# A change to a kernel

A Trainium2 kernel in raw Bass. Each change is traced through the code before it is run; then its result is given, and at the end why.

## The inputs

From the reference program:

~~~python
D_MODEL = 1024
BATCH = 1
SEQ = 256
DEPTH = 1
DEC_BATCH = 8
DEC_SEQ = 8
PAST_LEN = 2048
PAGE_SIZE = 128
W_LRU = D_MODEL
N_LRU_BLOCKS = 8
LRU_BLOCK = W_LRU // N_LRU_BLOCKS
CONV_WIDTH = 4
LRU_C = 8.0
RWKV_HEAD = 64
N_RWKV_HEADS = D_MODEL // RWKV_HEAD
W_RWKV = N_RWKV_HEADS * RWKV_HEAD
LORA_W = 64
LORA_A = 64
LORA_G = 160
RWKV_COLS = 3 * W_RWKV + LORA_W + LORA_A + LORA_G
GN_EPS = 64e-5
IN_COLS = 2 * W_LRU + RWKV_COLS + 2 * D_MODEL
N_GROUPS = 4
EXPERTS_PER_GROUP = 8
N_EXPERTS = N_GROUPS * EXPERTS_PER_GROUP
D_EXPERT = 256
TOP_K_INNER = 2
NORM_EPS = 1e-6
kernel_name = 'hawk_rwkv7_hier_moe_step'
~~~

The reference program's inputs, by name, type and shape:

~~~text
x_prompt: float32 [1, 256, 1024]
x_sample: float32 [8, 8, 1024]
state_conv: float32 [1, 8, 3, 1024]
state_lru: float32 [1, 8, 1024]
state_shift: float32 [1, 8, 3360]
state_wkv: float32 [1, 8, 16, 64, 64]
norm1: float32 [1, 1024]
w_in: float32 [1, 1024, 7456]
conv_w: float32 [1, 4, 1024]
conv_b: float32 [1, 1024]
lru_wx: float32 [1, 8, 128, 128]
lru_bx: float32 [1, 1024]
lru_wa: float32 [1, 8, 128, 128]
lru_ba: float32 [1, 1024]
lru_a_param: float32 [1, 1024]
rwkv_mu: float32 [1, 3360]
rwkv_w0: float32 [1, 1024]
rwkv_w2: float32 [1, 64, 1024]
rwkv_a0: float32 [1, 1024]
rwkv_a2: float32 [1, 64, 1024]
rwkv_g2: float32 [1, 160, 1024]
rwkv_k_k: float32 [1, 1024]
rwkv_k_a: float32 [1, 1024]
rwkv_r_k: float32 [1, 16, 64]
rwkv_ln_w: float32 [1, 1024]
rwkv_ln_b: float32 [1, 1024]
w_out: float32 [1, 1024, 1024]
norm2: float32 [1, 1024]
router_group: float32 [1, 1024, 4]
router_group_b: float32 [1, 4]
router_expert: float32 [1, 1024, 32]
router_expert_b: float32 [1, 32]
exp_gate: float32 [1, 32, 1024, 256]
exp_up: float32 [1, 32, 1024, 256]
exp_down: float32 [1, 32, 256, 1024]
final_norm: float32 [1024]
~~~

## The kernel

This version passes the check below. Parts that the changes do not touch are left out, as marked.

~~~python
from contextlib import ExitStack
import concourse.bass as bass
from concourse import mybir
F32 = mybir.dt.float32
I32 = mybir.dt.int32
U32 = mybir.dt.uint32
ALU = mybir.AluOpType
ACT = mybir.ActivationFunctionType
AX = mybir.AxisListType
P = 128
D = 1024
KC = D // P
# ... lines 13 to 22 left out
RWKV = 3 * D + 64 + 64 + 160
# ... lines 24 to 28 left out
CAP = 64
# ... lines 30 to 33 left out
COL = {"lx": 0, "ly": D, "r": 2 * D, "k": 3 * D, "v": 4 * D, "gl": 2 * D + RWKV, "gr": 3 * D + RWKV}
# ... lines 35 to 40 left out
        self.order, self.before = order, [x[1] for x in before]
# ... lines 42 to 60 left out
for _n, _w in (("ident", 128), ("misc", 4), ("blk", 128), ("blkmean", 128), ("maskp", 128), ("masks", 128), ("lev", 6 * 64),
# ... lines 62 to 67 left out
def make_consts():
# ... lines 69 to 74 left out
    put("ident", (r == q) * 1.0)
# ... lines 76 to 121 left out
def hawk_rwkv7_moe(nc, a, o):
    ctx = ExitStack()
    with ctx:
# ... lines 125 to 127 left out
        def S(name):
            if name not in sems:
                sems[name] = ctx.enter_context(nc.semaphore("s_" + name))
            return sems[name]
        bank = [ctx.enter_context(nc.psum_tensor(f"bank{j}", [P, 512], F32)) for j in range(8)]
# ... lines 133 to 135 left out
        ident, blk = C("ident"), C("blk")
# ... lines 137 to 160 left out
        scratch2 = sb("scratch2", [P, 3 * D])
        xt = scratch2[:, :].rearrange("p (t d) -> p t d", t=3)
        scratch = sb("scratch", [P, 4096])
        xn = scratch[:, 0:3 * D].rearrange("p (t d) -> p t d", t=3)
        strows = scratch[0:32, 3 * D:4 * D]
# ... lines 166 to 175 left out
        at = [0]
# ... lines 177 to 216 left out
        def stacked(n, rows=slice(0, P), swap=0):
# ... lines 218 to 237 left out
        def diag(e, h):
            return slice(64 * e + BLK * h, 64 * e + BLK * h + BLK)
        def cols5(h):
            return slice(BLK * h, BLK * h + BLK)
        def at64(e):
            return slice(64 * e, 64 * e + 64)
        def place(u, e):
            return (at64(e), slice(256, N)) if u == 4 else (at64(u % 2), slice(CH * (2 * (u // 2) + e), CH * (2 * (u // 2) + e) + CH))
# ... lines 246 to 252 left out
        rowst = sb("rowst", [P, 12])
# ... lines 254 to 256 left out
        wo = [wall[:, j * D:j * D + D] for j in range(7)] + [vecs[:, 8192:8192 + D]]
        x1 = wkv[:, 0:3 * D].rearrange("p (t d) -> p t d", t=3)
        xn2 = wkv[:, 3 * D:6 * D].rearrange("p (t d) -> p t d", t=3)
        x1h, xn2h = x1[:, 2, 0:512], xn2[:, 2, 0:512]
        ONE_HOT, ON_CHIP = 2, 2
        disp = wkv[:, 2560:2560 + 3 * ONE_HOT * CAP].rearrange("p (t e s) -> p t e s", t=3, e=ONE_HOT)
        fnh = scratch3[:, D:D + 512]
# ... lines 264 to 266 left out
        wdn = [scratch2[:, 0:2048], wall[:, 4096:6144], wkv[:, 3 * D:3 * D + 2048], xflat[:, 0:2048], None]
        dn_parts = {4: [wkv[:, 5 * D:6 * D], mflat[:, 2048:2560], xflat[:, 2048:2560]],
                    5: [wall[:, 6144:7168], wkv[:, 2560:3072], wkv[:, 6144:6656]]}
        def down(b, j, d):
            if b == RING:
                return once_dn[2 * j + d]
            if b < 4:
                return wdn[b][:, D * j + 512 * d:D * j + 512 * d + 512]
# ... lines 275 to 295 left out
        xg = [mflat[:, D * j:D * j + D] for j in range(2)]
        xg01 = mflat[:, 0:D]
# ... lines 298 to 300 left out
        ya = [wall[:, 0:3 * D].rearrange("p (t d) -> p t d", t=3), scratch[:, 0:3 * D].rearrange("p (t d) -> p t d", t=3)]
# ... lines 302 to 305 left out
        fnb = consts[:, CONST["blk"][0] + 640:CONST["blk"][0] + 640 + D]
# ... lines 307 to 330 left out
        xn2d = nc.dram_tensor("xn2d", (N, D), F32, kind="Internal").ap()
        ybuf = nc.dram_tensor("ybuf", (2 * QROWS, D), F32, kind="Internal").ap()
# ... lines 333 to 359 left out
        def _(sp):
# ... lines 361 to 363 left out
            sp.dma_start(wbuf["lx"][:], w_in[:, :, 5 * D:5 * D + 128]).then_inc(S("w_lx"), 16)
            sp.dma_start(wbuf["ly"][:], w_in[:, :, 5 * D + 128:5 * D + 256]).then_inc(S("w_ly"), 16)
# ... lines 366 to 368 left out
            sp.dma_start(wbuf["gl"][:, :, 0:32], w_in[:, :, 5 * D + 256:5 * D + 288]).then_inc(S("w_gl"), 16)
# ... lines 370 to 373 left out
            def next_loads(i, p):
                if i is not None:
                    free(i, "za")
                for dst, src in small:
                    sp.dma_start(dst, src[:, bass.ds(p * P, P)]).then_inc(S("w2a2_in"), 16)
# ... lines 379 to 390 left out
            def own_loads(i, first):
                for n in ["ly", "gl", "gr"]:
# ... lines 393 to 396 left out
                    if n == "ly":
                        if not first:
                            sp.wait_ge(S("s0t"), i)
                        for h in range(2):
                            for x in range(2):
                                src = heads[h, x, :, :, bass.ds(i, 1), :].rearrange("v b q k -> v b (q k)")
                                sp.dma_start(s0raw[at64(x), :, HEAD * h:HEAD * h + HEAD], src).then_inc(S("s0_in"), 16)
# ... lines 404 to 406 left out
                for dst, src in lora:
                    src = src[:, bass.ds(i * P, P)]
                    sp.dma_start(dst, src).then_inc(S("g2_in"), 16)
# ... lines 410 to 421 left out
            def load_gu(b, e):
                for g, name in enumerate(("exp_gate", "exp_up")):
                    if b < 5:
                        sp.dma_start(wgu[b][:, g].rearrange("p k f -> p (k f)"), gu_src(name, e)).then_inc(S(f"ewg{b}"), 16)
                    else:
                        for x in range(2):
                            sp.dma_start(shared[x][:, D * g:D * g + D], gu_src(name, e)[:, D * x:D * x + D]).then_inc(S("ewg5"), 16)
# ... lines 429 to 441 left out
            sp.dma_start(x1[:, 0:2, :], a["x_prompt"][0].rearrange("(t p) d -> p t d", p=P)).then_inc(S("x1_in"), 16)
            for h in range(2):
                c = slice(512 * h, 512 * h + 512)
                sp.dma_start(x1h[at64(h), :], a["x_sample"].rearrange("b t d -> (b t) d")[:, c]).then_inc(S("x1_in"), 16)
            def load_dn(b, e, parts=(0, 1, 2)):
                if b < 4:
                    sp.dma_start(wdn[b].rearrange("p (j d) -> p j d", j=2), dn_src(e)).then_inc(S(f"ewd{b}"), 16)
                else:
                    for x in parts:
                        t, (j, c0, c1) = dn_parts[b][x], ((0, 0, D), (1, 0, 512), (1, 512, D))[x]
# ... lines 452 to 468 left out
            sp.wait_ge(S("lg_ps"), 2)
# ... lines 470 to 472 left out
            sp.wait_ge(S("rows_ps"), 2)
# ... lines 474 to 506 left out
            for q in range(2):
                for t in range(2):
                    sp.dma_start(ya[q][:, t, :], ybuf[QROWS * q + t * P:QROWS * q + t * P + P, :]).then_inc(S(f"ya{q}{t}"), 16)
                for h in range(2):
                    src = ybuf[QROWS * q + NPROMPT:QROWS * q + N, 512 * h:512 * h + 512]
                    sp.dma_start(ya[q][at64(h), 2, 0:512], src).then_inc(S(f"ya{q}2"), 16)
            for t in range(2):
                sp.wait_ge(S("y_fin"), t + 1)
                sp.dma_start(o["y_p"][0, t * P:t * P + P, :], x1[:, t, :]).then_inc(S("stored"), 16)
            sp.wait_ge(S("y_fin"), 3)
            for h in range(2):
                sp.dma_start(o["y_s"].rearrange("b t d -> (b t) d")[:, 512 * h:512 * h + 512], x1h[at64(h), :]).then_inc(S("stored"), 16)
            sp.wait_ge(S("stored"), 128)
        @block.gpsimd
        def _(pool):
# ... lines 522 to 531 left out
            for q in range(2):
                for j in range(N // 64):
                    pool.dma_start(ybuf[QROWS * q + 64 * j:QROWS * q + 64 * j + 64, :].rearrange("r (n c) -> r n c", c=64),
                                   ident[0:64, None, 64:128].broadcast_to([64, D // 64, 64])).then_inc(S("pool_dma"), 16)
# ... lines 536 to 579 left out
        def _(pe):
            mm, tr = nc.tensor.matmul, nc.tensor.transpose
# ... lines 582 to 584 left out
            tr(bank[0][:, 0:128], vrows[:], ident).then_inc(S("vecT"), 1)
# ... lines 586 to 595 left out
            def states():
                pe.wait_ge(S("st_in"), 16 * 7)
                for c in range(KC):
                    tr(bank[2][:, 32 * c:32 * c + 32], strows[:, c * P:c * P + P], ident[0:32, 0:32])
                for c in range(NMU):
                    w = min(P, RWKV - c * P)
                    tr(bank[1][0:w, 8 * c:8 * c + 8], shrows[:, c * P:c * P + w], ident[0:8, 0:8])
                tr(bank[2][:, 256:256 + NMU + KC], murows[0:NMU + KC, :], ident[0:NMU + KC, 0:NMU + KC]).then_inc(S("vecT"), 1)
# ... lines 604 to 612 left out
            def unread(b, n):
                for _ in range(n):
                    mm(b, ident, ident[:, None, :].broadcast_to([P, b.shape[1] // P, P]), start=True, stop=True)
# ... lines 616 to 623 left out
            def proj(L, i, name, p, k0=0, k1=KC, needs=None):
                if k0 == 0:
                    room(L, i, name)
                    pe.wait_ge(S("w_" + name), p * 16 + (32 if name in ("lx", "ly", "gl") else 16))
                for k in range(k0, k1):
                    if needs and k == k1 - 1:
                        needs()
                    q = mm(tpbank(L, name), wbuf[name][:, k, :], xnT[:, k, :], start=(k == 0), stop=(k == KC - 1))
                if k1 == KC:
# ... lines 633 to 645 left out
            def turn(i, first, last):
# ... lines 647 to 665 left out
                for j in range(2):
# ... lines 667 to 670 left out
                    for e in range(2):
                        tr(b[:, 128 * e:128 * e + 128], stacked(2 * j + e), ident)
                    tr(b[:, 384:512], vm[:, 128 - c0:256 - c0], ident)
                    tr(b[:, 256:384], ar[:, 0, c0:c0 + 128], ident).then_inc(S("tm_ps"), 1)
                def samples():
                    pe.wait_ge(S("am"), i * 3 + 3)
                    for h in range(2):
                        unit = ident[:, at64(h)]
                        mm(bank[7][at64(h), 64 * h:64 * h + 64], bs, unit, start=True, stop=True)
                        mm(bank[7][at64(1 - h), 64 * h:64 * h + 64], ks, unit, start=True, stop=True)
                        mm(bank[7][at64(h), 128:192], ar[:, 0, 256:N], unit, start=True, stop=True)
                        q = mm(bank[7][at64(1 - h), 192:256], vm[:, 256:N], unit, start=True, stop=True)
                    q.then_inc(S("tm_ps"), 1)
                    pe.wait_ge(S("s0_in"), i * 64 + 64)
                    for b in range(4):
                        q = tr(bank[4][:, 128 * b:128 * b + 128], s0raw[:, b, :], ident)
# ... lines 687 to 697 left out
                def rows(g):
                    room(L, i, f"rows{g}")
                    for c in range(*ROWS[g]):
                        w, at = min(P, RWKV - c * P), P * (c - ROWS[g][0])
                        q = tr(bank[L.bank(f"rows{g}")][0:9, at:at + w], lastP[0:w, c, :], ident[0:w, 0:w])
# ... lines 703 to 734 left out
                for u in range(5):
                    for e in range(2):
                        q = mm(bank[5][at64(e), 64 * u:64 * u + 64], am[at64(1 - e), u, e, 0, :], UV[at64(1 - e), UVs(u, e), :],
# ... lines 738 to 770 left out
                def gate(k0, k1, needs=None):
                    for k in range(k0, k1):
                        if needs and k == k1 - 1:
                            needs()
                        q = mm(tpbank(L, "gr"), wbuf["gr"][:, k, :], xnT[:, k, :], start=(k == 0), stop=(k == KC - 1))
                    if k1 == KC:
# ... lines 777 to 781 left out
                for u in range(5):
                    for e in range(2):
                        b = bank[6][at64(e), 64 * u:64 * u + 64] if u < 4 else bank[7][at64(e), 256:N]
                        q = mm(b, Yd[at64(e), u, e, :], AK[at64(e), u, :], start=(u % 4 == 0), stop=False,
                               skip_group_check=True)
# ... lines 787 to 789 left out
                for h in range(2):
                    mm(bank[4][at64(h), 256:N], TA(4)[at64(h), :], Yd[at64(h), 4, h, :], start=True, stop=True)
                for u in range(4):
                    j, h = u // 2, u % 2
                    q = mm(bank[4][at64(h), 128 * j:128 * j + 128], TA(u), Yd[:, u].rearrange("p e c -> p (e c)"), start=True, stop=True)
                q.then_inc(S("pu_ps"), 1)
                def from_state(c):
                    cols = slice(CH * c, CH * c + CH)
# ... lines 798 to 800 left out
                    mm(bank[6][:, 128 * (c // 2):128 * (c // 2) + 128], pt[:, w:w + 2 * CH], St, start=False, stop=True,
                       skip_group_check=True).then_inc(S("u_ps"), 1)
                    mm(bank[5][:, 128 * c:128 * c + 128], ident, St, start=True, stop=False, skip_group_check=True)
                    mm(bank[3][:, cols], St, ar[:, 1, cols], start=(c == 1), stop=False, skip_group_check=True)
                def to_state(c):
# ... lines 806 to 808 left out
                    mm(bank[5][:, 128 * c:128 * c + 128], TM[:, 384 * j + 128 * e:384 * j + 128 * e + 128],
                       UV[:, n:n + 2, :].rearrange("p h v -> p (h v)"), start=(c == 0), stop=True, skip_group_check=True)                        .then_inc(S("st_ps"), 1)
                def inside(c):
                    j, e = c // 2, c % 2
                    for h in range(2):
                        mm(bank[3][at64(h), CH * c:CH * c + CH], UV[:, UVs(2 * j + h, e), :], am[:, 2 * j + h, e, 1, :], start=False, stop=True,
                           skip_group_check=True)
# ... lines 816 to 821 left out
                for c in range(1, NCH):
# ... lines 823 to 826 left out
                    if c == 1:
# ... lines 828 to 830 left out
                        for h in range(2):
                            q = mm(bank[7][at64(h), 256:N], ysm[:, 1].rearrange("p b t -> p (b t)"), ident[:, at64(h)],
                                   start=False, stop=True, skip_group_check=True)
# ... lines 834 to 837 left out
                for h in range(2):
                    q = mm(bank[3][at64(h), 256:N], UV[:, 8 + h, :], am[:, 4, h, 1, :], start=False, stop=True, skip_group_check=True)
                q.then_inc(S("y_ps"), 1)
                def lx(k0, k1):
                    for k in range(k0, k1):
# ... lines 843 to 849 left out
                for h in range(2):
                    q = mm(bank[2][at64(h), :], BK(4, h), uex[:, h].rearrange("p b v -> p (b v)"), start=True, stop=True)
# ... lines 852 to 857 left out
                tr(bank[4][:, 0:128], Sst[:, NCH - 1, :], ident)
                pe.wait_ge(S("supd"), i + 1)
                for b in range(4):
                    q = tr(bank[7][:, 128 * b:128 * b + 128], s1T[:, 2 * b:2 * b + 2, :].rearrange("p b v -> p (b v)"), ident)
# ... lines 862 to 864 left out
            def sample(b, i):
                for h in range(2):
                    c = slice(64 * h, 64 * h + 64)
                    q = mm(bank[7][c, 16 * b:16 * b + 16], s0T[c, b, :], ar_pt[c, :, TB * b:TB * b + TB],
                           start=False, stop=True, skip_group_check=True)
# ... lines 870 to 881 left out
            def out(t, k0, k1):
                t0, n = TILES[t]
                for k in range(k0, k1):
                    if t == 0:
                        if k == 7:
                            pe.wait_ge(S("wo_in"), 16)
                        else:
                            n_in = PAIRS + (2 if list(COL)[k] in ("lx", "ly", "gl") else 1)
                            pe.wait_ge(S("w_" + list(COL)[k]), 16 * n_in)
                        if k >= KC - 2:
                            pe.wait_ge(S("merged"), k + 1)
                    for h in range(2):
                        b = ob[2 * t + h][0:n] if t < 2 else ob[4][64 * h:64 * h + 64]
                        q = mm(b, merged[:, k, t0:t0 + n], wo[k][:, 512 * h:512 * h + 512], start=(k == 0), stop=(k == KC - 1))
                if k1 == KC or t == 2:
                    q.then_inc(S("wo_ps"), 1)
            def x2(t):
                n = TILES[t][1]
                pe.wait_ge(S("x1r"), t + 1)
                if t == 2:
                    pe.wait_ge(S("xn2T"), 3)
                    for c in range(4):
                        q = tr(bank[7][:, c * P:c * P + P], x1h[:, c * P:c * P + P], ident)
                    q.then_inc(S("x2T_ps"), 1)
                    return
                for j in range(2):
                    if t:
                        pe.wait_ge(S("xn2T"), 2 * t + j - 1)
                    for c in range(4):
                        d = (4 * j + c) * P
                        q = tr(bank[0 if j else 7][:, c * P:c * P + n], x1[0:n, t, d:d + P], ident[0:n, 0:n])
                    q.then_inc(S("x2T_ps"), 1)
            def both_halves(n_sq):
                pe.wait_ge(S("sumsq"), n_sq)
                for h in range(2):
                    q = mm(bank[1][at64(h), 0:1], C("i64"), rowst[:, 2:3], start=True, stop=True)
                q.then_inc(S("sum2"), 1)
            ob = [bank[j] for j in (0, 3, 4, 6, 2)]
            pe.wait_ge(S("sout"), PAIRS)
            out(0, 0, KC)
            for c in range(KC):
# ... lines 923 to 932 stand in the diff
            x2(0)
            out(2, 0, 4)
            x2(1)
            pe.wait_ge(S("rowP_c"), 1)
# ... lines 937 to 944 stand in the diff
            pe.wait_ge(S("Mk"), 1)
            ones, tri = C("ones"), C("tri")
            mm(bank[6][:, 0:64], tri, Mk[:, 0:2, :], start=True, stop=False, skip_group_check=True)
            for h in range(2):
                mm(bank[6][at64(h), 64:96], tri[0:64, 0:64], Mk[0:64, 2, :], start=False, stop=False, skip_group_check=True)
            mm(bank[6][:, 32:128], ones, Mk[:, 0, None, :].broadcast_to([P, 3, NE]), start=False, stop=False, skip_group_check=True)
            mm(bank[6][:, 64:128], ones, Mk[:, 1, None, :].broadcast_to([P, 2, NE]), start=False, stop=False, skip_group_check=True)
# ... lines 952 to 966 stand in the diff
                pe.wait_ge(S("hot"), 1)
                for c in range(6):
                    n = TILES[c % 3][1]
                    for x in range(2):
                        q = mm(bank[1][at64(x), 0:NE + NOV], cell[0:n, c, :], which[0:n, c, :], start=(c == 0), stop=(c == 5),
                               skip_group_check=True)
                q.then_inc(S("idx_ps"), 1)
            def T(b, src, top):
                r = at64(1 if top else 0)
                for k in range(KC):
                    q = tr(b[:, CAP * k:CAP * k + CAP], src[:, k:D:KC], ident[r, r])
                return q
            def GU(b, xT, w, e=None):
                for k in range(KC):
                    if e is not None and k % 4 == 0:
                        pe.wait_ge(S("gT"), e // 2 * 2 + 1 + k // 4)
                    for f in range(2):
                        q = mm(b[64 * f:64 * f + 64, 0:256], xT[:, k, :], gate_up(w, k)[:, :, 128 * f:128 * f + 128],
                               start=(k == 0), stop=(k == KC - 1))
                return q
            def DN(b, w):
                for j in range(2):
                    for d in range(2):
                        q = mm(b[64 * d:64 * d + 64, :], hT[:, 64 * j:64 * j + 64], down(w, j, d), start=(j == 0), stop=(j == 1))
                return q
            def landed(e, what):
                if e == RING:
                    pe.wait_ge(S("ew6"), 16 * 8)
                else:
                    pe.wait_ge(S(f"ew{what}{buf(e)}"), signals(buf(e), what) * use(e))
            def up(e):
                landed(e, "g")
                if e >= 2:
                    pe.wait_ge(S("h"), e - 1)
                GU(bank[2 + e % 2], xgT[:, e % 2], buf(e), e).then_inc(S("gu"), 1)
            def turn_rows(p):
                pe.wait_ge(S(f"xg{p % 2}"), 16 * ((p + 1) // 2))
                for k in range(KC):
                    c = P * (k % 4)
                    q = tr(bank[k // 4][:, c:c + P], xg[p % 2][:, k:D:KC], ident)
                    if k % 4 == 3:
                        q.then_inc(S("gT_ps"), 1)
            def turn_h(e):
                pe.wait_ge(S("h"), e + 1)
                tr(bank[4][:, 0:128], hh, ident).then_inc(S("hT_ps"), 1)
# ... lines 1012 to 1017 left out
            def slot_rows(part):
                if part == 0:
                    pe.wait_ge(S("dup"), 1)
                    for t in range(2):
                        for x in range(ON_CHIP):
                            q = tr(bank[5][:, 256 * t + 128 * x:256 * t + 128 * x + 128], dup[:, t, x, :], ident)
                else:
                    pe.wait_ge(S("late"), 1)
                    for x in range(ON_CHIP):
                        q = tr(bank[5][:, 64 * x:64 * x + 64], dup[0:64, 2, x, :], ident[0:64, 0:64])
                q.then_inc(S("late_ps"), 1)
            def final_gains(part):
                if part:
                    pe.wait_ge(S("late"), 3)
                for c in range(4):
                    r = NMU + KC + 4 * part + c
                    q = mm(bank[5][:, P * c:P * c + P], ident[0:NROWS, r:r + 1].broadcast_to([NROWS, P]), murows[:], start=True, stop=True)
                q.then_inc(S("late_ps"), 1)
            def hot_out(x):
                pe.wait_ge(S("ye"), NE - ON_CHIP + 1 + x)
                for t in range(3):
                    for d in range(2):
                        b = fb[2 * t + d][:] if t < 2 else fb[4][at64(d), :]
                        q = mm(b, slotT[t][at64(d), x, :], ye[at64(d), x, :], start=(x == 0), stop=(x == 1 and t < 2), skip_group_check=True)
# ... lines 1042 to 1072 left out
            with pe.If(n_ov > 0):
                with pe.Fori(0, NOV) as j:
                    pe.wait_ge(S("xg0"), j * 16 + 16 * (NE // 4))
                    pe.wait_ge(S("ye"), j + NE)
                    mm(bank[6][:, 0:128], ident, ident, start=True, stop=True)
# ... lines 1078 to 1081 left out
                    mm(bank[6][:, 0:128], ident, ident, start=True, stop=True)
                    GU(bank[3], xgT[:, 0], 0).then_inc(S("gu"), 1)
                    pe.wait_ge(S("h"), j + (NE + 1))
                    tr(bank[3][:, 256:384], hh, ident).then_inc(S("hT_ps"), 1)
                    pe.wait_ge(S("hT"), j + (NE + 1))
                    mm(bank[6][:, 0:128], ident, ident, start=True, stop=True)
                    DN(bank[6], 0).then_inc(S("dn"), 1)
            for q in range(2):
                pe.wait_ge(S(f"ya{q}2"), 32)
                last = mm(fb[4][:], gate2[q][:], ya[q][:, 2, 0:512], start=False, stop=(q == 1), skip_group_check=True)
# ... lines 1092 to 1094 left out
        def _(act):
# ... lines 1096 to 1106 left out
            for t, (_, n) in enumerate(TILES):
                act.wait_ge(S(f"x_in{t}"), 16)
                A(xn[0:n, t, :], xt[0:n, t, :], ACT.Square, accum_out=rowst[0:n, t:t + 1]).then_inc(S("sumsq"), 1)
                act.wait_ge(S("sumsq"), t + 1)
                A(rowst[0:n, 3 + t:4 + t], rowst[0:n, t:t + 1], ACT.Sqrt, bias=misc[0:n, 2:3], scale=1.0 / D).then_inc(S("rms"), 1)
# ... lines 1112 to 1114 left out
            A(lst[:, 1, :], lst[:, 0, :], ACT.Exp, scale=-1.0).then_inc(S("lsa"), 1)
            act.wait_ge(S("lsa"), 2)
            A(lst[:, 2, :], lst[:, 1, :], ACT.Ln, bias=misc[:, 3:4]).then_inc(S("lsa"), 1)
            for j, (n, w) in enumerate((("r", 128), ("k", 128), ("v", 32))):
                act.wait_ge(S("pre_mm"), j + 1)
                act.wait_ge(S("zeroed"), 3)
                A(pad1[n][0:w, 1:257], bank[5 + j][0:w, 0:256], ACT.Copy)
                A(seq(pad1[n], 257, 1, 1, 9)[0:w], s88(bank[5 + j][0:w, 256:N]), ACT.Copy).then_inc(S("pre_c"), 1)
            act.wait_ge(S("pre_mix"), 1)
            A(lw[0:64, 0, :], lw[0:64, 0, :], ACT.Tanh)
            A(lw[:, 1, :], lw[:, 1, :], ACT.Tanh, scale=0.5)
            A(lw[0:32, 2, :], lw[0:32, 2, :], ACT.Tanh, scale=0.5).then_inc(S("lwt"), 1)
            def evac_pad(L, i, name, buf, pad):
                tp_ready(act, L, i, name)
                A(buf[:, pad:pad + 256], tpbank(L, name)[:, 0:256], ACT.Copy)
                A(seq(buf, pad + 256, pad, pad, pad + TB), s88(tpbank(L, name)[:, 256:N]), ACT.Copy).then_inc(S("taken_a"), 1)
# ... lines 1131 to 1133 left out
            def decay(L, i, p):
                act.wait_ge(S("cum"), p + 1)
                A(rD[:], wsh[:], ACT.Exp, scale=0.5 * E_M05)
                A(dec[:], wsh[:], ACT.Exp, scale=-0.5 * E_M05)
                A(ex[:, 0:256].rearrange("p (u c) -> p u c", c=CH)[:, :, 1:CH], wsh[:, 0:256].rearrange("p (u c) -> p u c", c=CH)[:, :, 0:CH - 1],
                  ACT.Exp, scale=-0.5 * E_M05)
                A(s88(ex[:, 256:N])[:, :, 1:TB], s88(wsh[:, 256:N])[:, :, 0:TB - 1], ACT.Exp, scale=-0.5 * E_M05).then_inc(S("dec"), 1)
            def rate_in(L, i, p):
# ... lines 1142 to 1144 left out
                A(tw[:], tpbank(L, "zw"), ACT.Tanh, bias=half[:, bass.ds(p, 1)], scale=0.5).then_inc(S("taken_a"), 1)
            def rate(L, i, p):
                tp_ready(act, L, i, "za")
                A(ta[:], tpbank(L, "za"), ACT.Tanh, bias=half[:, bass.ds(p + 8, 1)], scale=0.5).then_inc(S("taken_a"), 1)
            def key(p):
                act.wait_ge(S("mixed"), p * 3 + 5)
                A(kk2[:], km[:], ACT.Square, scale=vT[:, bass.ds(p + VEC["k_k"], 1)]).then_inc(S("kk2"), 1)
            def rows(L, i, g):
                c0, w = P * ROWS[g][0], min(P * ROWS[g][1], RWKV) - P * ROWS[g][0]
                tp_ready(act, L, i, f"rows{g}")
                dst = rowP[0][:, c0:c0 + w] if g < 5 else rowP[1][:, c0 - NROW0:c0 - NROW0 + w]
                A(dst, bank[L.bank(f"rows{g}")][0:9, 0:w], ACT.Copy).then_inc(S("taken_a"), 1)
# ... lines 1157 to 1159 left out
            def turn(i, first, last):
# ... lines 1161 to 1165 left out
                A(ysb[:], tpbank(L, "ly"), ACT.Copy).then_inc(S("taken_a"), 1)
# ... lines 1167 to 1169 left out
                for j in range(2):
                    if j:
                        tp_ready(act, L, i, "bon")
                        A(bsum, tpbank(L, "bon"), ACT.Copy).then_inc(S("taken_a"), 1)
                    b = bank[5 + j]
                    act.wait_ge(S("tm_ps"), i * 3 + (j + 1))
                    A(TM[:, 384 * j:384 * j + 384], b[:, 0:384], ACT.Copy)
                    for e in range(2):
                        q = A(UV[at64(1 - e), 4 * j + 2 * e:4 * j + 2 * e + 2, :],
                              b[at64(1 - e), 384:512].rearrange("p (h v) -> p h v", h=2), ACT.Copy)
                    q.then_inc(S("tm"), 1)
                act.wait_ge(S("tm_ps"), i * 3 + 3)
                A(TM[:, 768:960], bank[7][:, 0:192], ACT.Copy)
                for h in range(2):
                    q = A(UV[at64(1 - h), 8 + h, :], bank[7][at64(1 - h), 192:256], ACT.Copy)
                q.then_inc(S("tm"), 1)
                act.wait_ge(S("s0t"), i + 1)
                A(s0T[:], bank[4][:].rearrange("p (b v) -> p b v", b=NB), ACT.Copy).then_inc(S("s0c"), 1)
                act.wait_ge(S("akv"), i + 1)
                A(AK[:], bank[5][:, 0:N].rearrange("p (u c) -> p u c", u=5), ACT.Copy).then_inc(S("akv_c"), 1)
                act.wait_ge(S("u_gelu"), i + 1)
                A(tu[:], tu[:], ACT.Tanh, scale=0.7978845608028654).then_inc(S("tu"), 1)
# ... lines 1192 to 1201 left out
                A(tgl[:], tpbank(L, "gl"), ACT.Tanh, scale=0.5).then_inc(S("taken_a"), 1)
# ... lines 1203 to 1210 left out
                A(tgx[:], tpbank(L, "gx"), ACT.Tanh, bias=half[:, bass.ds(i + 16, 1)], scale=0.5).then_inc(S("taken_a"), 1)
                tp_ready(act, L, i, "ga")
                A(tga[:], tpbank(L, "ga"), ACT.Tanh, bias=half[:, bass.ds(i + 24, 1)], scale=0.5).then_inc(S("taken_a"), 1)
                taken(act, L, i, "ga")
                A(la[:], tga[:], ACT.Exp, bias=ls4[:, bass.ds(i, 1)], scale=ls4[:, bass.ds(i, 1)])
                A(lth[:], tga[:], ACT.Tanh, bias=ls4[:, bass.ds(i, 1)], scale=ls4[:, bass.ds(i, 1)]).then_inc(S("la"), 1)
                def u_copy(c):
                    j, e = c // 2, c % 2
                    act.wait_ge(S("u_ps"), i * NCH + c + 1)
                    A(UV[at64(e), 4 * j + 2 * e:4 * j + 2 * e + 2, :],
                      bank[6][at64(e), 128 * j:128 * j + 128].rearrange("p (h v) -> p h v", h=2), ACT.Copy).then_inc(S("uv"), 1)
# ... lines 1222 to 1225 left out
                A(pt[:, pt_at[3]:pt_at[3] + 2 * CH], bank[4][:, 192:N], ACT.Copy)
                A(pt[:, 0:3 * CH], bank[4][:, 0:192], ACT.Copy).then_inc(S("pu"), 1)
                u_copy(1)
                act.wait_ge(S("sm_ps"), i + 1)
                A(ysm[:].rearrange("p x b t -> p b x t"), bank[7][:, 0:128].rearrange("p (b x t) -> p b x t", b=NB, x=2),
                  ACT.Copy).then_inc(S("ysm"), 1)
                u_copy(2)
                act.wait_ge(S("us_ps"), i + 1)
                for h in range(2):
                    q = A(UV[at64(h), 8 + h, :], bank[7][at64(h), 256:N], ACT.Copy)
# ... lines 1236 to 1238 left out
                A(tgr[:], tpbank(L, "gr"), ACT.Tanh, scale=0.5).then_inc(S("taken_a"), 1)
# ... lines 1240 to 1250 left out
                for h in range(2):
                    A(so_p[at64(h), :], bank[4][at64(h), at64(h)], ACT.Copy)
                A(so_s[:], bank[7][:].rearrange("p (b c) -> p b c", b=4), ACT.Copy).then_inc(S("sout"), 1)
# ... lines 1254 to 1259 left out
                for h in range(2):
                    for x in range(2):
                        act.dma_start(o["wkv_s"][0].rearrange("(b x) (q h) v k -> h x v b q k", h=2, x=2)[h, x, :, :, bass.ds(i, 1), :]
                                      .rearrange("v b q k -> v b (q k)"), so_s[at64(x), :, 64 * h:64 * h + 64]).then_inc(S("wkv_out"), 16)
# ... lines 1264 to 1276 left out
            def square(t, ready):
                n = TILES[t][1]
                act.wait_ge(S(ready), t + 1)
                if t == 2:
                    A(xn2h, x1h, ACT.Square, accum_out=rowst[:, 2:3]).then_inc(S("sumsq"), 1)
                else:
                    A(xn2[0:n, t, :], x1[0:n, t, :], ACT.Square, accum_out=rowst[0:n, t:t + 1]).then_inc(S("sumsq"), 1)
            def root(t, k):
                n = TILES[t][1]
                if t == 2:
                    act.wait_ge(S("sum2"), k)
                    A(rowst[:, 5:6], bank[1][:, 0:1], ACT.Sqrt, bias=misc[:, 2:3], scale=1.0 / D).then_inc(S("rms"), 1)
                    return
                act.wait_ge(S("sumsq"), 3 * k + t + 1)
                A(rowst[0:n, 3 + t:4 + t], rowst[0:n, t:t + 1], ACT.Sqrt, bias=misc[0:n, 2:3], scale=1.0 / D).then_inc(S("rms"), 1)
            def cols(t):
                t0, n = TILES[t]
                if t == 2:
                    act.wait_ge(S("x2T_ps"), 5)
                    A(xn2T[:, :, t0:N].rearrange("p (h c) t -> p c h t", h=2), bank[7][:].rearrange("p (c h t) -> p c h t", c=4, h=2),
                      ACT.Copy).then_inc(S("xn2T"), 1)
                    return
                for j in range(2):
                    act.wait_ge(S("x2T_ps"), 2 * t + j + 1)
                    A(xn2T[:, 4 * j:4 * j + 4, t0:t0 + n],
                      bank[0 if j else 7][:].rearrange("p (c t) -> p c t", c=4)[:, :, 0:n], ACT.Copy).then_inc(S("xn2T"), 1)
            square(0, "x1r")
            root(0, 1)
            act.wait_ge(S("rowL_ps"), 1)
            A(rowL[0], bank[1][0:36, :], ACT.Copy)
            A(rowL[1], bank[5][0:36, :], ACT.Copy).then_inc(S("rowP_c"), 1)
            act.wait_ge(S("rowP_c"), 1)
            for h in range(2):
                c = slice(512 * h, 512 * h + 512)
                for dst, src in ((o["conv_p"][0, 0][:, c], rowL[h][0:3, :]), (o["conv_s"][0].rearrange("b j d -> (b j) d")[:, c], rowL[h][3:27, :]),
                                 (o["lru_p"][0][:, c], rowL[h][27:28, :]), (o["lru_s"][0][:, c], rowL[h][28:36, :])):
                    act.dma_start(dst, src).then_inc(S("rows_out"), 16)
            square(1, "x1r")
            root(1, 1)
            cols(0)
            cols(1)
            square(2, "x1r")
            cols(2)
            root(2, 1)
# ... lines 1321 to 1326 stand in the diff
            act.wait_ge(S("dexp"), 1)
            A(dg[:], dg[:], ACT.Exp).then_inc(S("gexp"), 1)
            act.wait_ge(S("dexp"), 2)
            A(r1[:, :, 7:8], r1[:, :, 6:7], ACT.Exp).then_inc(S("gexp"), 1)
            for j in range(2):
                act.wait_ge(S("rows_ps"), j + 1)
                A(xg01[:, 512 * j:512 * j + 512], bank[3 if j else 0][:], ACT.Copy).then_inc(S("rows_c"), 1)
            for e in range(NE):
                act.wait_ge(S("gu"), e + 1)
                if e:
                    act.wait_ge(S("h"), e)
                A(th, bank[2 + e % 2][:, 0:128], ACT.Tanh, scale=0.5).then_inc(S("th"), 1)
                if e:
                    act.wait_ge(S("dn"), e)
                act.wait_ge(S("hT_ps"), e + 1)
                A(hT, bank[4][:, 0:128], ACT.Copy).then_inc(S("hT"), 1)
                if e in (14, 16):
                    part = (e - 14) // 2
                    act.wait_ge(S("late_ps"), 3 + part)
                    A(fnb[:, 512 * part:512 * part + 512], bank[5][:], ACT.Copy).then_inc(S("late"), 1)
                if e == NE - 2:
                    act.wait_ge(S("late"), 4)
                    for h in range(2):
                        A(fnh[at64(h), :], fnb[at64(h), 512 * h:512 * h + 512], ACT.Copy).then_inc(S("late"), 1)
            act.wait_ge(S("ov"), 1)
            n_ov = act.value_load(ovi[0:1, NOV:NOV + 1], min_val=0, max_val=NOV)
            with act.If(n_ov > 0):
                with act.Fori(0, NOV) as j:
                    act.wait_ge(S("gu"), j + (NE + 1))
                    A(th, bank[3][:, 0:128], ACT.Tanh, scale=0.5).then_inc(S("th"), 1)
                    act.wait_ge(S("hT_ps"), j + (NE + 1))
                    A(hT, bank[3][:, 256:384], ACT.Copy).then_inc(S("hT"), 1)
            A(warm[:], misc[:, 3:4], ACT.Sqrt)
            for t in range(3):
                square(t, "x2r")
                root(t, 2)
            act.wait_ge(S("rows_out"), 128)
            act.wait_ge(S("wkv_out"), 80 * PAIRS)
        @block.vector
        def _(dve):
            TT, TS, STT, CP = nc.vector.tensor_tensor, nc.vector.tensor_scalar, nc.vector.scalar_tensor_tensor, nc.vector.tensor_copy
# ... lines 1368 to 1380 left out
            def by_row(t):
                n = TILES[t][1]
                dve.wait_ge(S("rms"), t + 1)
                ch.step(nc.vector.reciprocal(rowst[0:n, 6 + t:7 + t], rowst[0:n, 3 + t:4 + t]))
                TS(rstd[0:n, t, 0:n], ident[0:n, 0:n], rowst[0:n, 6 + t:7 + t], None, MUL).then_inc(S("xn"), 1)
# ... lines 1386 to 1401 left out
            for j, n in enumerate(("w0", "a0", "lru_bx", "lru_ba")):
                ch.go(TS(half[:, 8 * j:8 * j + 8], vT[:, VEC[n]:VEC[n] + 8], 0.5, None, MUL))
            dve.wait_ge(S("lsa"), 3)
            ch.step(STT(lst[:, 0, :], vT[:, VEC["a_param"]:VEC["a_param"] + 8], 0.0, lst[:, 2, :], MIN, SUB))
            ch.go(TS(ls4[:], lst[:, 0, :], 4.0, None, MUL))
# ... lines 1407 to 1431 left out
            for j in range(3):
                q = CP(rowst[:, 9 + j:10 + j], misc[:, 3:4])
                q.then_inc(S("mixed" if j else "pre_mix"), 1)
            CP(rowst[:, 8:9], misc[:, 3:4]).then_inc(S("mixed"), 1)
            dve.wait_ge(S("lwt"), 1)
            ch.go(TS(lw[:, 1, :], lw[:, 1, :], 0.5, 0.5, MUL, ADD))
            TS(lw[0:32, 2, :], lw[0:32, 2, :], 0.5, 0.5, MUL, ADD).then_inc(S("lw"), 1)
# ... lines 1439 to 1442 left out
            def key(ch, p):
                ch.go(TS(kk[:], km[:], vcol("k_k", p), None, MUL))
            def decays(ch, L, i):
                taken(dve, L, i, "zw")
                ch.step(TS(tw[:], tw[:], 1.0, None, ADD))
                nc.vector.tensor_tensor_scan(wsh[:], C("m0"), tw[:], 0.0, MUL, ADD).then_inc(S("cum"), 1)
            def rates(ch, L, i, p):
                taken(dve, L, i, "za")
                ch.step(TS(ta[:], ta[:], 0.5, 0.5, MUL, ADD))
                ch.step(TS(kp[:], ta[:], 1.0, vcol("k_a", p), SUB, MUL))
# ... lines 1453 to 1458 left out
            def norm2(L, i):
                tp_ready(dve, L, i, "ss")
                TS(nrm[:], tpbank(L, "ss"), 1e-24, None, MAX).then_inc(S("taken_d"), 1)
            def operands(ch, p, part):
                if part == 0:
                    dve.wait_ge(S("nrm"), p + 1)
                    ch.step(nc.vector.reciprocal(nrm[:], nrm[:]))
# ... lines 1466 to 1483 left out
            def gn_end(ch, L, i, p, part):
                step = ch.step
                if part == 0:
                    dve.wait_ge(S("dve_lru"), p * DVE_LRU + DVE_LRU)
                    taken(dve, L, i, "var")
                    ch.go(nc.vector.reciprocal(gns[:], gns[:]))
                elif part == 1:
                    ch.wait()
                    step(TT(yc[:], yc[:], gns[:], MUL))
                    ch.go(TS(yc[:], yc[:], vcol("ln_w", p), vcol("ln_b", p), MUL, ADD))
# ... lines 1494 to 1499 left out
            def turn(i, first, last):
# ... lines 1501 to 1532 left out
                step(TS(ysq[:], ysq[:], 0.044715, 1.0, MUL, ADD))
# ... lines 1534 to 1556 left out
                step(TS(cacc[:, 0:344], pad3[:, 0:344], vcol("conv_w", i), vcol("conv_b", i), MUL, ADD))
# ... lines 1558 to 1603 left out
                step(TS(lm[:], lth[:], -1.0, 1.0, MUL, ADD))
                step(nc.vector.reciprocal(lm[:], lm[:]))
                state(1)
                step(STT(lm[:], lth[:], -2.0, lm[:], MUL, MUL))
                TS(lm[:], lm[:], 1e-34, None, MAX).then_inc(S("m2"), 1)
# ... lines 1609 to 1638 left out
                    dve.wait_ge(S("supd"), i + 1)
                    totals(ch)
                dve.wait_ge(S("lm"), i + 1)
                step(MS(lm[:, 0:1], 1.0))
                step(STT(tgx[:], tgx[:], 0.5, lm[:], MUL, MUL))
                step(TT(fix[:], la[:, 256:N:TB], cvT[:, bass.ds(i, 1), 24:32].rearrange("p o b -> p (o b)"), MUL))
                go(TT(tgx[:, 256:N:TB], tgx[:, 256:N:TB], fix[:], ADD))
                step(MS(la[:, 256:N:TB], 0.0))
                assert last or ch.n == DVE_PER, ch.n
            dve.wait_ge(S("const_in"), 16)
            ch = Chain(dve, S("dve_chain"))
            mixed(ch, AHEAD, 0, 0, "r", rm)
            decays(ch, AHEAD, 0)
            mixed(ch, AHEAD, 0, 0, "k", km)
            key(ch, 0)
            rates(ch, AHEAD, 0, 0)
            mixed(ch, AHEAD, 0, 0, "v", vm)
            norm2(AHEAD, 0)
            scaled(ch, 0)
            operands(ch, 0, 0)
            operands(ch, 0, 1)
            totals(ch)
            assert ch.n == DVE_AHEAD, ch.n
            turn(0, True, False)
            with dve.Fori(1, PAIRS - 1) as i:
                turn(i, False, False)
            turn(PAIRS - 1, False, True)
            lru_end(LAST, PAIRS - 1, PAIRS - 1)
            tail = Chain(dve, S("dve_tail"), PAIRS - 1, DVE_TAIL)
            for part in range(3):
                gn_end(tail, LAST, PAIRS - 1, PAIRS - 1, part)
            ch = Chain(dve, S("dve_rt"))
            go, step = ch.go, ch.step
            EQ, GE, GT, LE = ALU.is_equal, ALU.is_ge, ALU.is_gt, ALU.is_le
            RED = nc.vector.tensor_reduce
            ob = [bank[j] for j in (0, 3, 4, 6, 2)]
            dve.wait_ge(S("x1_in"), 16 * 3)
            def inverse(t):
# ... lines 1677 to 1684 stand in the diff
            def logits(t):
                step(STT(lg[:, t, :], bank[4 if t == 2 else 5][:, 64 * t:64 * t + NG + NE], rowst[:, 6 + t:7 + t], rb[:], MUL, ADD))
            dve.wait_ge(S("rt_in"), 16 * 6)
            TT(rw[:], rw[:], muT[:, NMU:, None].broadcast_to([P, KC, NG + NE]), MUL).then_inc(S("rw_n"), 1)
            for t in range(3):
                dve.wait_ge(S("wo_ps"), t + 1 if t < 2 else 4)
                for h in range(2 if t < 2 else 1):
                    c = slice(512 * h, 512 * h + 512)
                    x = x1[:, t, c] if t < 2 else x1h
                    q = TT(x, x, ob[2 * t + h][:], ADD)
                q.then_inc(S("x1r"), 1)
                if t == 2:
                    dve.wait_ge(S("lg_ps"), 1)
# ... lines 1698 to 1705 stand in the diff
                return r1[:, :, j:j + 1]
            def first_max(x, m, pref, cnd, out, n):
                step(RED(col(m), x, AX.X, MAX))
                step(TT(cnd, x, col(m).broadcast_to([P, 3, n]), EQ))
                step(TT(cnd, cnd, pref[:, None, :].broadcast_to([P, 3, n]), MUL))
                step(RED(col(m + 10), cnd, AX.X, MAX))
                step(TT(out, cnd, col(m + 10).broadcast_to([P, 3, n]), EQ))
            first_max(lg[:, :, 0:NG], 0, C("g4"), cg[:], ohg[:], NG)
            step(TT(le[:], lg[:, :, NG:].rearrange("p t (g e) -> p t e g", g=NG), ohg[:, :, None, :].broadcast_to([P, 3, NE_G, NG]),
                    MUL))
            step(RED(leg[:], le[:], AX.X, ADD))
            first_max(leg[:], 1, C("g8"), cand[:], oh[0][:], NE_G)
            step(STT(leg[:], oh[0][:], -3e38, leg[:], MUL, ADD))
            first_max(leg[:], 2, C("g8"), cand[:], oh[1][:], NE_G)
            step(TT(cand[:], oh[0][:], oh[1][:], ADD))
            TT(Mk[:].rearrange("p t (g e) -> p t g e", g=NG), ohg[:, :, :, None].broadcast_to([P, 3, NG, NE_G]),
               cand[:, :, None, :].broadcast_to([P, 3, NG, NE_G]), MUL).then_inc(S("Mk"), 1)
            TT(dg[:], lg[:, :, 0:NG], col(0).broadcast_to([P, 3, NG]), SUB).then_inc(S("dexp"), 1)
            TT(col(6), col(2), col(1), SUB).then_inc(S("dexp"), 1)
            for q in range(2):
                go(TT(OH[q], ohg[:, :, :, None].broadcast_to([P, 3, NG, NE_G]),
                      oh[q][:, :, None, :].broadcast_to([P, 3, NG, NE_G]), MUL))
            dve.wait_ge(S("Mk"), 1)
            dve.wait_ge(S("cnt_ps"), 1)
            first = sl6[:].rearrange("p (t e) -> p t e", t=3)
            step(STT(first, bank[6][:, 0:96].rearrange("p (t e) -> p t e", t=3)[:, :, 0:ONE_HOT], 1.0, Mk[:, :, 0:ONE_HOT], ADD, MUL))
            TT(disp, first[:, :, :, None].broadcast_to([P, 3, ONE_HOT, CAP]),
               C("j64")[:, None, None, :].broadcast_to([P, 3, ONE_HOT, CAP]), EQ).then_inc(S("disp"), 1)
            go(CP(slot[:], bank[6][:, 0:96].rearrange("p (t e) -> p t e", t=3)))
            go(STT(sl2, bank[6][:, 0:96].rearrange("p (t e) -> p t e", t=3)[:, :, NE - ON_CHIP:], 1.0, Mk[:, :, NE - ON_CHIP:], ADD, MUL))
            step(CP(cnt[:], bank[6][:, 96:128]))
            step(TS(xe[:], cnt[:], CAP + 0.5, None, GT))
            for j in range(2, (N - 1) // CAP + 1):
                step(STT(xe[:], cnt[:], CAP * j + 0.5, xe[:], GT, ADD))
            step(nc.vector.tensor_tensor_scan(incl[:], C("ones")[:, 0:32], xe[:], 0.0, MUL, ADD))
            step(TT(exb[:], incl[:], xe[:], SUB))
            step(TS(exb[:], exb[:], float(CAP), float((NE - 1) * CAP + 1), MUL, ADD))
            step(TT(exb[:], exb[:], C("e64"), SUB))
            OH_S = le[:].rearrange("p t e g -> p t (e g)")
            step(TS(OH_S, slot[:], CAP - 0.5, None, GT))
# ... lines 1746 to 1767 left out
            go(TS(ovf[:, 0:NOV], ovf[:, 0:NOV], NE - 1.0, None, MIN))
# ... lines 1769 to 1771 left out
            step(TS(rowf[:], bank[1][:, 0:NE + NOV], float(EMPTY), None, ADD))
            step(TS(tokf[:], rowf[:], QROWS - 0.5, -float(QROWS), GE, MUL))
# ... lines 1774 to 1777 left out
            def gates():
                step(TS(rowf[:], rowf[:], 2.0, C("half01"), MUL, ADD))
# ... lines 1780 to 1782 left out
                step(TS(col(4), col(7), 1.0, None, ADD))
                step(TT(col(4), col(4), col(3), MUL))
                step(nc.vector.reciprocal(col(8), col(4)))
                step(TT(col(9), col(8), col(7), MUL))
            def slots():
# ... lines 1788 to 1791 left out
                for q in range(2):
                    go(TS(gate2[q][:], ident, r1[:, 2, 8 + q:9 + q], None, MUL))
# ... lines 1794 to 1854 left out
            def combine(q, t):
                dve.wait_ge(S(f"ya{q}{t}"), 16)
                go(STT(x1[:, t, :], ya[q][:, t, :], r1[:, t, 8 + q:9 + q], x1[:, t, :], MUL, ADD))
# ... lines 1858 to 1861 left out
            for t in range(3):
                dve.wait_ge(S("fin_ps"), t + 1)
                for h in range(2 if t < 2 else 1):
                    x = x1[:, t, 512 * h:512 * h + 512] if t < 2 else x1h
# ... lines 1866 to 1870 left out
            for t in range(3):
                dve.wait_ge(S("rms"), 7 + t)
                inverse(t)
                scale(t, fnh if t == 2 else fnb, "y_fin")
# ... lines 1875 to 1899 left out
~~~

## The check

Each version is built for the chip and then run in the instruction-level simulator with its race detector on. The run must end, and the outputs must be finite and agree with the reference within bounds. A version can fail by a data race, a semaphore race, a deadlock, NaN or inf, wrong values, a read of memory that it has not written, or a refusal by the build. The simulator fills memory that was never written with NaN and refuses most reads of bytes that still belong to an earlier tile. The race detector takes semaphore waits and drains, with what follows from them, as order. Queue order serves between TensorE's matmuls and transposes, except in the row-tile case below; on another engine it does not order a compute instruction's write after an earlier compute instruction's read, whatever the distance. It also counts as data races, when nothing orders them, two engines on one PSUM bank and 32-partition quadrant, reads included; two matmuls from different row tiles of one tiling mode into one bank and quadrant; and two Pool instructions in which different Q7 cores both read or both write the same 16 partitions, the cores being counted from each operand's start partition. A wait on an engine's compute instruction covers its earlier compute instructions. Most reads of SBUF or PSUM bytes last written under another tensor's name are refused, padding included.

## Change 1, to the kernel above

~~~diff
--- before.py
+++ after.py
@@ -923,10 +923,10 @@
                 q = tr(bank[1 if c < 4 else 5][0:36, 128 * (c % 4):128 * (c % 4) + 128], lastL[:, c, :], ident)
             q.then_inc(S("rowL_ps"), 1)
             out(1, 0, KC)
-            def logits(t):
+            def logits(t, k0=0, k1=KC):
                 t0, n = TILES[t]
                 pe.wait_ge(S("xn2T"), min(2 * t + 2, 5))
-                for k in range(KC):
+                for k in range(k0, k1):
                     for r in ([slice(0, P)] if t < 2 else [at64(0), at64(1)]):
                         q = mm(bank[4 if t == 2 else 5][r, 64 * t:64 * t + NG + NE], xn2T[:, k, t0:t0 + n], rw[:, k, :], start=(k == 0), stop=(k == KC - 1))
                 return q
@@ -937,8 +937,9 @@
             pe.wait_ge(S("rw_n"), 1)
             logits(0)
             out(2, 4, KC)
-            logits(1).then_inc(S("lg_ps"), 1)
+            logits(1, 0, 4)
             x2(2)
+            logits(1, 4, KC).then_inc(S("lg_ps"), 1)
             both_halves(6)
             logits(2).then_inc(S("lg_ps"), 1)
             unread(bank[2][:], 5)
@@ -952,15 +953,21 @@
             mm(bank[6][:, 96:128], ones[0:64, :], Mk[0:64, 2, :], start=False, stop=True, skip_group_check=True).then_inc(S("cnt_ps"), 1)
             unread(bank[2][:], 1)
             pe.wait_ge(S("disp"), 1)
+            pe.wait_ge(S("xn2"), 3)
             for h in range(2):
-                b, c = bank[3 if h else 0], slice(512 * h, 512 * h + 512)
-                for t in range(2):
-                    mm(b[:], disp[:, t].rearrange("p e s -> p (e s)"), xn2[:, t, c], start=(t == 0), stop=False)
-                mm(b[:], disp[at64(h), 2].rearrange("p e s -> p (e s)"), xn2h[at64(h), :], start=False, stop=True).then_inc(S("rows_ps"), 1)
-            pe.wait_ge(S("rows_c"), 2)
+                b = bank[3 if h else 0][:].rearrange("s (k q) -> s k q", k=4)
+                for g in range(2):
+                    mm(b, disp[:, g].rearrange("p e s -> p (e s)"), xn2[:, g, :].rearrange("p (q k) -> p k q", k=KC)[:, 4 * h:4 * h + 4, :],
+                       start=(g == 0), stop=False, skip_group_check=True)
+                    q = mm(b[:, :, at64(g)], disp[at64(g), 2].rearrange("p e s -> p (e s)"),
+                           xn2h[at64(g), :].rearrange("p (q k) -> p k q", k=KC)[:, 4 * h:4 * h + 4, :],
+                           start=False, stop=True, skip_group_check=True)
+                q.then_inc(S("rows_ps"), 1)
             for k in range(KC):
                 c = P * (k % 4)
-                q = tr(bank[1 if k < 4 else 4][:, c:c + P], xg01[:, k:D:KC], ident)
+                if k % 4 == 0:
+                    pe.wait_ge(S("rows_c"), k // 4 + 1)
+                q = tr(bank[1 if k < 4 else 4][:, c:c + P], xg01[:, P * k:P * k + P], ident)
                 if k % 4 == 3:
                     q.then_inc(S("gT_ps"), 1)
             def places():
@@ -1321,6 +1328,8 @@
             for t in range(2):
                 act.wait_ge(S("xn2"), t + 1)
                 act.dma_start(xn2d[t * P:t * P + P, :], xn2[:, t, :]).then_inc(S("xn2d"), 16)
+            act.wait_ge(S("rstd2"), 1)
+            A(xn2h, x1h, ACT.Copy, scale=rowst[:, 8:9]).then_inc(S("xn2"), 1)
             act.wait_ge(S("xn2"), 3)
             for h in range(2):
                 act.dma_start(xn2d[NPROMPT:N, 512 * h:512 * h + 512], xn2h[at64(h), :]).then_inc(S("xn2d"), 16)
@@ -1677,8 +1686,7 @@
                 n = P if t == 2 else TILES[t][1]
                 step(nc.vector.reciprocal(rowst[0:n, 6 + t:7 + t], rowst[0:n, 3 + t:4 + t]))
             def plain(t):
-                dst, x = (xn2h, x1h) if t == 2 else (xn2[:, t, :], x1[:, t, :])
-                TS(dst, x, rowst[:, 6 + t:7 + t], None, MUL).then_inc(S("xn2"), 1)
+                TS(xn2[:, t, :], x1[:, t, :], rowst[:, 6 + t:7 + t], None, MUL).then_inc(S("xn2"), 1)
             def scale(t, gains, sem):
                 x = x1h if t == 2 else x1[:, t, :]
                 STT(x, x, rowst[:, 6 + t:7 + t], gains, MUL, MUL).then_inc(S(sem), 1)
@@ -1698,8 +1706,12 @@
                     logits(0)
                     logits(1)
                 dve.wait_ge(S("rms"), 4 + t)
-                inverse(t)
-                plain(t)
+                if t < 2:
+                    inverse(t)
+                    plain(t)
+                else:
+                    nc.vector.reciprocal(rowst[:, 8:9], rowst[:, 5:6]).then_inc(S("rstd2"), 1)
+                    dve.wait_ge(S("rstd2"), 1)
             dve.wait_ge(S("lg_ps"), 2)
             logits(2)
             def col(j):
~~~

### Trace

1. Hunks in order.
- H1: PE `logits` gains `k0, k1`; bank 5 or 4, `xn2T` wait.
- H2: `logits(1)` split around `x2(2)`; bank 5, bank 7, `lg_ps`, `x2T_ps`.
- H3: new `pe.wait_ge(S("xn2"), 3)`; gather matmuls into banks 0 and 3 rewritten with permuted columns and per-half sample matmuls; `rows_ps`; `rows_c` waits split; transposes read `xg01` contiguously into banks 1 and 4.
- H4: ACT writes `xn2h` with a scaled Copy; `rstd2`, `xn2`, `rowst[:, 8:9]`.
- H5: `plain` loses t = 2.
- H6: DVE reciprocal for t = 2 increments new `rstd2`, then waits on it.

2. H1, H2. Is the bank 5 group of `logits(1)` broken by `x2(2)`? k = 0..3 write `bank[5][:, 64:100]` with start at k = 0; `x2(2)` writes `bank[7]` only; k = 4..7 accumulate on intact bits. `lg_ps` still reaches 1 after k = 7. Can the later increment close a cycle? `x2(2)` waits `x1r` ≥ 3; DVE runs `q.then_inc(S("x1r"), 1)` for t = 2 before `dve.wait_ge(S("lg_ps"), 1)`, and needs `wo_ps` ≥ 4, raised by `out(2, 4, KC)` ahead of `logits(1, 0, 4)`. `xn2T` ≥ 3 is implied by the wait for min(4, 5) = 4 in `logits(1)`. No cycle.

3. H6. `inverse(2)` was `reciprocal(rowst[:, 8:9], rowst[:, 5:6])`; the new line is identical. `dve.wait_ge(S("rms"), 6)` covers `root(2, 1)`. `dve.wait_ge(S("rstd2"), 1)` orders DVE `logits(2)`, which reads `rowst[:, 8:9]`. `rstd2` has one increment. `Chain` is left out; it loses one step, and the printed asserts on `ch.n` concern the earlier chain.

4. H4. Operands: SBUF in and out on 128 partitions, a `[128,1]` pointer scale on Copy. The Trainium skill, ScalarE: Activation LUTs, gives scale as an immediate or a per-partition pointer; whether the builder restricts it for Copy is not printed. The earlier write of `xn2h` is `square(2, "x1r")` on ACT: it increments `sumsq` to 6, `both_halves(6)` waits, `root(2, 1)` waits `sum2`, then `rms` 6, then `rstd2`. Ordered. `xn2` increments: 1 and 2 from DVE `plain(0)`, `plain(1)`; ACT waits `xn2` ≥ 2 before adding 3, and `rstd2` follows both on DVE. The value 3 has one source. The later rewrite of `rowst[:, 8:9]` by the final `inverse(2)` follows `rms` ≥ 9 from ACT, covering the Copy. `x1h` is rewritten after `fin_ps`, which follows PE's `xn2` ≥ 3 wait.

5. H3, the new wait. `disp` no longer covers `xn2h`, since DVE does not write it; `pe.wait_ge(S("xn2"), 3)` closes that, and covers `xn2[:, 0:2]`. ACT reaches the Copy needing only `xn2` 1, 2 and `rstd2`, none behind PE's gather. Other readers of `xn2h` go through `xn2d`, issued after `act.wait_ge(S("xn2"), 3)`.

6. H3, values. Old transpose k read columns d = 8q + k. New bank h holds (k, q) for k = 4h..4h+3, column 128(k − 4h) + q = `xn2[.., 8q + k]`. ACT copies to `xg01[:, 512j:512j+512]`, so `xg01[:, P*k + q]` = d 8q + k. Sample half g holds d = 512g + 8q' + k, so q = 64g + q', matching `b[:, :, at64(g)]`. Shapes: moving 4 × 128 and 4 × 64, within one bank. Start only at g = 0 on all 512 columns; later matmuls add. Does anyone else read `xg01` in the old layout? SP waits `rows_ps` ≥ 2, its following lines are left out.

7. H3, split waits. k = 0 waits `rows_c` ≥ 1 and reads columns 0..511, written by copy j = 0; k = 4 waits 2 and reads 512..1023. Bank 1 writes: the last ACT read, `root(2, 1)`, precedes the copy on ACT, covered by `rows_c` ≥ 1. Bank 4's DVE reader `logits(2)` precedes `Mk`. ACT meanwhile reads bank 3, a different bank. `rows_ps` stays 1 then 2; at `rows_ps` 1, ACT reads bank 0 while PE writes bank 3.

8. H3, row tiles. The sequence for h = 0, all into bank 0, output partitions 0..127 (128 columns of `disp`):
- A: g = 0, K rows 0..127, full array.
- B: `disp[at64(0), 2]`, rows 0..63, tile 64 × 128 at row 0.
- C: g = 1, rows 0..127, full array.
- D: `disp[at64(1), 2]`, rows 64..127, tile 64 × 128 at row 64.
B and D are different row tiles of one tiling mode, writing the same bank and all four quadrants (columns differ, which does not matter for bank × quadrant). The old code put `at64(0)` in bank 0 and `at64(1)` in bank 3, so this pairing is new. No semaphore wait lies between B and D; only C does.

9. Does C order them? The Trainium skill, PSUM — Partial Sum Buffer, states that different row tiles cannot share a bank at once and software must synchronise them. The check says queue order serves between TensorE instructions except across row tiles, with order following transitively. B to C is a change between tiling modes, not two row tiles of one mode; C to D likewise. C occupies rows 0..127, so it overlaps the rows of both B and D. The interleaving of g puts C exactly there. The passing code shows the same device: `mm(bank[6][:, 0:128], ident, ident, start=True, stop=True)` stands between tiled groups in the overflow loop with no use for its result. That is supporting evidence only; the closing argument is B before C, C before D by queue order on shared rows.

10. Next neighbours. For h = 1, D of bank 0 is followed by full-array A into bank 3; B, C, D repeat there. The final D is followed by `rows_c` waits. In bank 0, B for h = 0 and the earlier `x2(1)` transposes are full-array and long consumed through `xn2T` ≥ 4. The matmul before A, `unread(bank[2][:], 1)`, is full-array in another bank.

11. Weighing. Semaphore counts, values and split waits close. The riskiest new access is D into the bank B wrote, from another row tile; the line that closes it is the full-array `mm(b, disp[:, g]..., start=(g == 0))` for g = 1 between them. If the detector does not accept that as order, a data race is met there on every schedule. Second comes a possible refusal of the pointer scale on Copy or the strided operands. The forecast is a pass.

Verdict before the run: it passes the check (chance of passing: 66 in 100).

### Result

The version failed with a data race.

~~~text
PsumBankConflict: PSUM bank conflict (core 0): PE WRITE(bank0) and the earlier PE WRITE(bank0) both use PSUM bank 0, partitions 0-31, and nothing orders them: the earlier instruction is PE instruction #2881 and engine PE is only synchronized with PE instructions through #2878. PSUM collision: two Tensor Engine matmuls from different row tiles (stationary operands at SBUF partitions 0 and 64, tiling mode 64x128) write the same PSUM bank quadrant (partitions 0-127 and 0-127) without ordering. The PE array runs different row tiles of one tiling mode concurrently; on trn2 this is NRT error 1004 (PSUM_COLLISION) at 4 or more fp32 columns per matmul and silently wrong sums at 1-2 columns.
Prior Instruction I-2347 :  PE Matmult out=[dt.float32@bank0_set:[[512, 128], [128, 4], [1, 64]]] in=[dt.float32@wkv_set+5120:[[6848, 64], [1, 4], [8, 64]], dt.float32@wkv_set+2816:[[6848, 64], [1, 128]]] start_tensor_calc=False stop_tensor_calc=True tile_size=(64, 128) tile_position=(0, 0) 
Current Instruction I-2349 :  PE Matmult out=[dt.float32@bank0_set+64:[[512, 128], [128, 4], [1, 64]]] in=[dt.float32@wkv_set+443392:[[6848, 64], [1, 4], [8, 64]], dt.float32@wkv_set+441088:[[6848, 64], [1, 128]]] start_tensor_calc=False stop_tensor_calc=True tile_size=(64, 128) tile_position=(64, 0)  update:S[s_rows_ps]++1
~~~

## Trying a fix

Step 8 found this pair: B is I-2347, position (0, 0), and D is I-2349, position (64, 0), both in bank 0. Step 9 wrongly let C order them. A repair must make D wait on B's own increment, for bank 3 too.

~~~diff
--- before.py
+++ after.py
@@ -960,7 +960,11 @@
                     mm(b, disp[:, g].rearrange("p e s -> p (e s)"), xn2[:, g, :].rearrange("p (q k) -> p k q", k=KC)[:, 4 * h:4 * h + 4, :],
                        start=(g == 0), stop=False, skip_group_check=True)
+                    if g:
+                        pe.wait_ge(S("rows_tile"), h + 1)
                     q = mm(b[:, :, at64(g)], disp[at64(g), 2].rearrange("p e s -> p (e s)"),
                            xn2h[at64(g), :].rearrange("p (q k) -> p k q", k=KC)[:, 4 * h:4 * h + 4, :],
                            start=False, stop=True, skip_group_check=True)
+                    if g == 0:
+                        q.then_inc(S("rows_tile"), 1)
                 q.then_inc(S("rows_ps"), 1)
             for k in range(KC):
~~~

Each row-0 matmul raises `rows_tile`, and the row-64 matmul in the same bank waits for it, at 1 in bank 0 and 2 in bank 3. The second increment is ordered after the first wait, and PE needs no other engine, so no cycle arises. `rows_ps` keeps its counts. The risks are one more semaphore, a clash with a left-out name, or a fault that this early stop hid in the permuted layout; a pass is likely. Chance of passing: 84 in 100.

The patched version passed the check.

The run confirms that ordering the two row tiles in each bank removes the race and that no second fault that the check reports stood behind it; the patched version was not run on a chip. The patch cures the fault: `rows_tile` makes a real order and keeps the permuted layout. The try's "must" is too strict: by the check, a drain between B and D, or a wait on C, which covers B, would order them as well. One loop serves banks 0 and 3, so both are mended.

## Why change 1 failed

The deciding rule comes from the check: queue order does not serve across row tiles, and two matmuls from different row tiles of one tiling mode may not share a bank and quadrant without order. The Trainium skill, PSUM — Partial Sum Buffer, leaves that order to software. A full-array matmul queued between the two adds no link that the detector counts.

Before the change `bank[3 if h else 0]` went with `disp[at64(h), 2]`, so these sample matmuls put one row tile in each bank. The message gives such a collision as NRT error 1004 on trn2 at 4 or more fp32 columns per matmul; each of these writes 256.

The trace in hindsight. Step 8 had the exact pair and noted that no semaphore wait lay between B and D. Step 9 dismissed it: "the closing argument is B before C, C before D by queue order on shared rows". The check's text grants "what follows from them" to semaphore waits and drains; step 9's "with order following transitively" extended that to queue order, which the text excludes across row tiles. The `mm(bank[6][:, 0:128], ident, ident, ...)` analogy showed nothing about row tiles in one bank.

Step 10 is also wrong where it counts "B for h = 0" among the full-array instructions in bank 0: step 8 and the message both give it as a 64x128 row tile. Nor can `xn2T` ≥ 4 show that B is finished, since PE waits for that count in `logits(1)` before it issues B. Step 11 named the race, repeated that the full-array line closes it, and still forecast a pass. The refusal that it ranked second, of the pointer scale or the strided operands, did not come: the patched version keeps both and passed.

To carry over. When a change sends matmuls from different row tiles of one tiling mode, such as `at64(0)` and `at64(1)`, into one PSUM bank and quadrant, look for a drain or a semaphore wait that orders the second after the first. A PE wait on the first's own increment does so; a full-array matmul between them does not count in this check.
